# A change to a kernel

A Trainium2 kernel in raw Bass. Each change is traced through the code before it is run; then its result is given, and at the end why.

## The inputs

From the reference program:

~~~python
D_MODEL = 2048
BATCH = 1
SEQ = 256
DEPTH = 1
N_META = 16
BLOCK_Q = 128
D_MIX = D_MODEL
D_ATTN = D_MIX // 2
D_CONV = D_MIX - D_ATTN
ATTN_HEAD_DIM = 128
N_ATTN_HEADS = D_ATTN // ATTN_HEAD_DIM
CONV_GROUP_DIM = 128
N_CONV_GROUPS = D_CONV // CONV_GROUP_DIM
GROUP_DIM = 128
N_GROUPS = D_MIX // GROUP_DIM
CONV_WIDTH = 3
D_FF = -(-8 * D_MODEL // (3 * 256)) * 256
D_IN = 3 * D_ATTN + 3 * D_CONV + N_ATTN_HEADS
EPS = 1e-6
NEG = -1e30
GRID_W = 64
CTX_LEN = 256
MLA_HEADS = 8
MLA_NOPE = 128
MLA_ROPE = 64
MLA_V = 128
MLA_Q_RANK = 512
MLA_KV_RANK = 512
MLA_SCALE = (MLA_NOPE + MLA_ROPE) ** -0.5
ROPE_BASE = 10000.0
NA_HEADS = 4
NA_HEAD_DIM = 128
NA_KH = 8
NA_KW = 16
NA_SCALE = NA_HEAD_DIM ** -0.5
FN_GROUPS = 4
FN_CH = 128
MLA_WIDTH = MLA_HEADS * MLA_V
NA_WIDTH = NA_HEADS * NA_HEAD_DIM
FN_WIDTH = FN_GROUPS * FN_CH
MIX_WIDTH = MLA_WIDTH + NA_WIDTH + FN_WIDTH
IN_SPLITS = (MLA_Q_RANK, MLA_KV_RANK, MLA_ROPE, NA_WIDTH, NA_WIDTH, NA_WIDTH, FN_WIDTH)
def setup_inputs(seed=0):
    out = dict(first_inputs(seed))
    for name, value in second_inputs(seed + 1).items():
        if name != "x":
            out[name + "_2"] = value
    return out
def setup_inputs(seed=0):
    import zlib
    import numpy as np
    out = dict(_drawn_inputs(seed))
    spreads = {}
    factors = {'out_gain': 3.505,
     'norm_ffn': 4.808,
     'final_norm': 2.731,
     'g_attn_2': 8.0,
     'g_ffn_2': 4.315,
     'g_q_2': 8.0,
     'g_kv_2': 8.0,
     'na_rpb_2': 8.0,
     'conv_b_2': 4.97,
     'g_final_2': 2.781}
    for name, (base, spread) in spreads.items():
        noise = np.random.default_rng([zlib.crc32(name.encode()), seed]).standard_normal(out[name].shape)
        drawn = base * np.exp(spread * noise) if base else spread * noise
        out[name] = __import__('jax').numpy.asarray(drawn.astype(out[name].dtype))
    for name, factor in factors.items():
        out[name] = (out[name] * factor).astype(out[name].dtype)
    return out
~~~

## The kernel

This version passes the check below. Parts that the changes do not touch are left out, as marked.

~~~python
from contextlib import ExitStack
import numpy as np
import concourse.bass as bass
from concourse import mybir
F32 = mybir.dt.float32
F32R = mybir.dt.float32r
ALU = mybir.AluOpType
ACT = mybir.ActivationFunctionType
AX_X = mybir.AxisListType.X
P = 128
D = 2048
KT = D // P
# ... lines 13 to 15 left out
HEADS = 8
# ... lines 17 to 22 left out
NA_HEADS = 4
# ... lines 24 to 27 left out
HW = 256
# ... lines 29 to 35 left out
LAST_FIRST = (2, 3, 0, 1)
# ... lines 37 to 61 left out
LAYERS = ([Layer("kv1", 1, 8, 4, x_at=(12, 14, 15, 17, 18, 20, 22, 24, 25, 27, 28, 30)), Layer("f1", 1, 1, 2, tiles=1),
# ... lines 63 to 66 left out
          + [Layer("joint", 2, 2, 4, loop=False, x_at=(0, 1, 2, 3, 4, 4, 5, 5, 6, 6, 7, 7)), Layer("kr", 1, 1, 2, tiles=1),
             Layer("xonly", 3, 2, 4, loop=False, x_at=(0, 2, 4, 6)),
             Layer("vn", 1, 2, 4, tiles=4), Layer("uk", 1, 4, 1), Layer("uq", 1, 6, 1),
             Layer("uv", 1, 4, 1, tiles=4), Layer("out2", 4, 2, 4, loop=False)]
# ... lines 71 to 86 left out
LY = {_l.name: _l for _l in LAYERS}
# ... lines 88 to 111 left out
def build(nc, tokens, ctx_tokens, cols_d, tables1_d, tables2_d, stream, mod_stream, c_rows, na_bias_d, w_fnet_d, out):
    stack = ExitStack()
    with stack:
        def sem(name):
            return stack.enter_context(nc.semaphore(name))
# ... lines 117 to 152 left out
        tmp = at("tmp", [P, 4, HW], F32, o_work)
        sqb = at("sqb", [P, 2, 2, HW], F32, o_work + 4096)
# ... lines 155 to 195 left out
        kn_m = at("kn_m", [P, HEADS, 2 * NX], F32, o + 32768)
        vt_m = at("vt_m", [P, 4, 1024], F32, o + 49152)
# ... lines 198 to 219 left out
        ps = stack.enter_context(nc.psum_tensor("ps", [P, 8, 512], F32))
# ... lines 221 to 234 left out
        first_tokens_in = [sem(f"first_tokens_in{b}") for b in range(2)]
        first_raw_full, first_hi, first_lo, warm_zero = sem("first_raw_full"), sem("first_hi"), sem("first_lo"), sem("warm_zero")
        raw_full = [sem(f"raw_full{s}") for s in range(RING)]
        hi_done = sem("hi_done")
        lo_done = sem("lo_done")
        chunk_used = sem("chunk_used")
        tmp_ready = sem("tmp_ready")
        bank_free = sem("bank_free")
        res_done = sem("res_done")
        wm_full = [sem(f"wm_full{s}") for s in range(2)]
        wm_used = sem("wm_used")
        ctx_dot = sem("ctx_dot")
        mod_done = sem("mod_done")
        gm_done = sem("gm_done")
        sq_ready, sq_added = sem("sq_ready"), sem("sq_added")
        mix_hi, mix_lo, mix_row, k_scaled = sem("mix_hi"), sem("mix_lo"), sem("mix_row"), sem("k_scaled")
        stat_ready, std_ready, inv_ready, rstd_ready = sem("stat_ready"), sem("std_ready"), sem("inv_ready"), sem("rstd_ready")
        sum_sq, sum_added, tile0_done = sem("sum_sq"), sem("sum_added"), sem("tile0_done")
        gsum_step, rstd_copied, qsq_ready, kvsq_ready = sem("gsum_step"), sem("rstd_copied"), sem("qsq_ready"), sem("kvsq_ready")
        csq_ready, csq_added = sem("csq_ready"), sem("csq_added")
        kvsq_added, qsq_added = sem("kvsq_added"), sem("qsq_added")
        cxn_ready, cx_hi, cx_done = sem("cxn_ready"), sem("cx_hi"), sem("cx_done")
        xn_ready, xs_hi, xs_ready = sem("xn_ready"), sem("xs_hi"), sem("xs_ready")
        x_final = sem("x_final")
        hg_ready = sem("hg_ready")
        hu_hi, hu_ready, plain_scaled = sem("hu_hi"), sem("hu_ready"), sem("plain_scaled")
        f_act, f_dve, cq_psum, cq_ready = sem("f_act"), sem("f_dve"), sem("cq_psum"), sem("cq_ready")
        vt_ready, vtok_ready = sem("vt_ready"), sem("vtok_ready")
        s_ready, s_taken, max_ready, exp_ready = sem("s_ready"), sem("s_taken"), sem("max_ready"), sem("exp_ready")
        rsum_ready, p_ready = sem("rsum_ready"), sem("p_ready")
        pt_psum, pt_ready, o_ready, y_ready = sem("pt_psum"), sem("pt_ready"), sem("o_ready"), sem("y_ready")
        conv_u, conv_w0, conv_step, conv_sq = sem("conv_u"), sem("conv_w0"), sem("conv_step"), sem("conv_sq")
        gn_stat, conv_stat, gn_std, gn_r, gn_bc = sem("gn_stat"), sem("conv_stat"), sem("gn_std"), sem("gn_r"), sem("gn_bc")
        gn_y, gn_hi, gn_ready = sem("gn_y"), sem("gn_hi"), sem("gn_ready")
        sg_ready, hv_ready, hid_hi, hid_ready = sem("sg_ready"), sem("hv_ready"), sem("hid_hi"), sem("hid_ready")
        cv_step, pads_zero = sem("cv_step"), sem("pads_zero")
        na_bias_ready = sem("na_bias_ready")
        fn_a, fn_ab, fn_b, fn_sp, fn_c = sem("fn_a"), sem("fn_ab"), sem("fn_b"), sem("fn_sp"), sem("fn_c")
        y2_hi, y2_ready = sem("y2_hi"), sem("y2_ready")
        s2_ready, s2_half, max2_ready, nmax2_ready = sem("s2_ready"), sem("s2_half"), sem("max2_ready"), sem("nmax2_ready")
# ... lines 275 to 280 stand in the diff
        out_done = sem("out_done")
        NORMS = {"mix": (N1, KT), "ffn1": (NX, KT), "ctx": (NX, KT), "final1": (NX, KT), "attn2": (NX, KT),
                 "kv": (2 * NX, 4), "q": (NX, 4), "ffn2": (NX, KT), "final2": (NX, KT)}
        NTH = {name: i for i, name in enumerate(NORMS)}
        STAT = {name: NTH[name] - (NTH[name] > NTH["final1"]) for name in NORMS}
        def token_tiles(name):
            n = NORMS[name][0]
            return [(th, min(P, n - th * P)) for th in range(-(-n // P))]
        def token_columns(name):
            whole, rest = divmod(NORMS[name][0], P)
            return [(P, 0, whole)] + ([(rest, whole, whole + 1)] if rest else [])
        def unscaled(n):
            return hu[n // 8][:, n % 8]
        def ffn1_rows(k):
            return xnf[:, 1024 + k % 4 * NX:1024 + k % 4 * NX + NX]
        def ffn1_group(b):
            return xnf[:, 1024:1024 + 4 * NX].rearrange("p (a n) -> p a n", a=4), hs[:, 4 * b:4 * b + 4, 0, :], hs[:, 4 * b:4 * b + 4, 1, :]
        def xn_slots(name):
            return 8 * N1 // NORMS[name][0]
        def xn_tile(name, k):
            n = NORMS[name][0]
            return xnf[:, k % xn_slots(name) * n:k % xn_slots(name) * n + n]
        def tok_std(name):
            return tok[:, 4 * NTH[name]:4 * NTH[name] + 4]
        def tok_inv(name):
            return tok[:, 64 + 4 * NTH[name]:64 + 4 * NTH[name] + 4]
        SPLIT, n_split = {}, 0
        for name in ("ffn1", "attn2", "kv", "q", "ffn2"):
            SPLIT[name] = n_split
            n_split += NORMS[name][1]
        SUMS, ADD0, n_sum, n_add = {}, {}, 0, 0
        for name in ("out1", "dn1c", "out2", "dn2c"):
            SUMS[name], ADD0[name] = n_sum, n_add
            n_sum += LY[name].its * LY[name].halves + 1
            n_add += LY[name].its * LY[name].halves + 1 + (name in FOLDED) + 2 * (name in DIRECT)
        def final_half(ly, it, hf):
            return ly.name in SUMS and it == ly.its - 1 and hf == ly.halves - 1
        def direct(ly, it, hf):
            return ly.name in DIRECT or final_half(ly, it, hf)
        CONCAT, n_concat = {}, 0
# ... lines 321 to 350 left out
        def last_chunk(ly, it, hf):
            return ly.base + (hf + 1) * ly.c - 1 + it * ly.cpi
# ... lines 353 to 446 left out
        def _(act):
            def split_hi(v, slot, turn):
                act.wait_ge(raw_full[slot], 16 * (turn + 1))
                act.wait_ge(chunk_used, v + 1)
                act.activation(hi[:, slot, :], raw[:, slot, :], ACT.Copy).then_inc(hi_done, 1)
            def prepare(ly, it, hf, first=0, last=None):
                for j in range(first, ly.c if last is None else last):
                    a = ahead(ly, it, hf, j)
                    if a is not None:
                        split_hi(*a)
            def second_halves(ly, it, hf, chunk=None):
                act.wait_ge(chunk_used, (last_chunk(ly, it, hf) if chunk is None else chunk) + 5)
                for t in range(2):
                    bank = (2 * hf + t) % 4
                    act.activation(tmp[:, bank, :], ps[:, bank, NX:2 * NX], ACT.Copy).then_inc(tmp_ready, 1)
# ... lines 462 to 470 left out
            def norm_hi(name, dst, shift=None, after=None):
                for k in range(NORMS[name][1]):
                    act.wait_ge(xn_ready, SPLIT[name] + k + 1)
                    if shift is None:
                        act.activation(dst(k), xn_tile(name, k), ACT.Copy).then_inc(xs_hi, 1)
# ... lines 476 to 479 left out
            def first_tile(k):
                act.activation(xs1[:, k, 0, :], h[:, k, :], ACT.Copy, scale=col("norm_mix", k)).then_inc(mix_hi, 1)
# ... lines 482 to 497 left out
            act.wait_ge(chunk_used, 1)
            act.activation(hi[:, 0, 0:CW // 2], raw[:, 0, 0:CW // 2], ACT.Copy).then_inc(first_hi, 1)
# ... lines 500 to 503 left out
            act.activation(hi[:, 0, CW // 2:CW], raw[:, 0, CW // 2:CW], ACT.Copy).then_inc(hi_done, 1)
# ... lines 505 to 513 left out
            def take_plain(hf, chunk):
                act.wait_ge(bank_free, 4 + 2 * hf)
                act.wait_ge(chunk_used, chunk + 5)
                for t in range(2):
                    act.activation(z[:, 2 * hf + t, :], ps[:, (2 * hf + t) % 4, 0:N1], ACT.Copy).then_inc(bank_free, 1)
# ... lines 519 to 530 left out
            take_plain(2, last_chunk(kv, 0, 2))
# ... lines 532 to 537 left out
            take_plain(3, last_chunk(kv, 0, 3))
            prepare(kv, 0, 4, 0, 2)
            act.wait_ge(rstd_ready, NTH["mix"] + 1)
            act.activation(mix_r[:, :], ps[:, 5, 0:N1], ACT.Copy).then_inc(mix_row, 1)
            prepare(kv, 0, 4, 2)
            take_plain(4, last_chunk(kv, 0, 4))
            for hf in range(5, kv.halves):
                prepare(kv, 0, hf)
                take_plain(hf, last_chunk(kv, 0, hf))
# ... lines 547 to 553 left out
            act.activation(pick[0:HEADS, :], ident[0:HEADS, 0:HEADS], ACT.Copy)
            for n in range(16):
                prepare(LY["q1"], 0, n // 4, n % 4, n % 4 + 1)
                if n == 9:
                    act.wait_ge(f_dve, 5)
                    act.activation(flr[0:HEADS, 0, :], fl[0:HEADS, 2, :], ACT.Copy).then_inc(f_act, 1)
                if n % 2 == 0 and n < 12:
# ... lines 561 to 563 left out
                    act.activation(vtok[0:rows, i % 3, 512 * (i // 3):512 * (i // 3) + 512], ps[0:rows, 4 + i % 2, :],
                                   ACT.Copy, scale=tok_inv("mix")[0:rows, i % 3:i % 3 + 1]).then_inc(vtok_ready, 1)
# ... lines 566 to 571 left out
            def normalised(hd):
                for qt in range(2):
                    u = 2 * hd + qt
                    act.wait_ge(rsum_ready, u + 1)
                    act.activation(p1[:, hd % 2, qt, :], p1[:, hd % 2, qt, :], ACT.Copy, scale=att[:, 2, u:u + 1])\
                       .then_inc(p_ready, 1)
            def take_pt(hd):
                act.wait_ge(pt_psum, hd + 1)
                act.activation(pt1[:, 0:2, :], ps[:, 6, :].rearrange("p (k n) -> p k n", k=2), ACT.Copy)
                act.activation(pt1[0:NM, 2, :], ps[0:NM, 7, 0:NX], ACT.Copy).then_inc(pt_ready, 1)
            def take_y(hd):
                act.wait_ge(o_ready, hd + 1)
                act.activation(z[:, 16 + hd, NM:N1], ps[:, 7, NX:2 * NX], ACT.Copy)
# ... lines 585 to 587 left out
            def conv_first(hf):
                kind, g = conv_half(hf)
                if kind == "u":
                    act.wait_ge(conv_u, g + 1)
                    act.activation(z[:, 40 + g, 0:NX], z[:, 32 + g, NM - 2:N1 - 2], ACT.Copy, scale=col("conv1", g)).then_inc(conv_w0, 1)
# ... lines 593 to 601 left out
            def gn_high(b):
                act.wait_ge(gn_y, 4 * b + 4)
                out_ = ysh[:, 4 * b:4 * b + 4, 0, :] if b < 2 else ysc[:, 4 * b - 8:4 * b - 4, 0, :]
                act.activation(out_, gx[:, b % 2 * 4:b % 2 * 4 + 4, :], ACT.Copy).then_inc(gn_hi, 1)
# ... lines 606 to 634 left out
            def plain_hi(n):
                act.activation(unscaled(n)[:, 0, :], hx[:, n, :], ACT.Copy, scale=col("norm_ffn", n)).then_inc(hu_hi, 1)
            def gained(n):
                act.activation(hg[:, n, :], hx[:, n, :], ACT.Copy, scale=gm[:, 2, n:n + 1]).then_inc(hg_ready, 1)
            def final_gained(n):
                act.activation(hg_final[:, n, :], hx[:, n, :], ACT.Copy, scale=col("g_final", n)).then_inc(fin_gained, 1)
# ... lines 641 to 696 left out
            def ffn1_hi(b):
                act.wait_ge(xn_ready, 4 * b + 4)
                rows, part_hi, _ = ffn1_group(b)
                act.activation(part_hi, rows, ACT.Copy).then_inc(xs_hi, 4)
            def gated(ly, gate_src, gate_step, before_last=None):
                part = ly.name == "up1s"
                def body(it):
# ... lines 704 to 724 left out
                    for t in range(2):
                        n = HID[ly.name] + it * 2 + t
                        act.wait_ge(hv_ready, n + 1)
                        act.activation(hid[:, bass.ds(it * 2 + t + ly.tile0, 1), 0, :].rearrange("p a n -> p (a n)"), hv[:, t, :],
                                       ACT.Copy).then_inc(hid_hi, 1)
# ... lines 730 to 792 left out
            def latents(it, hf):
                if (it, hf) == (0, 1):
                    token_std("kv")
                if (it, hf) == (1, 0):
                    act.wait_ge(rstd_ready, NTH["kv"] + 1)
                    act.activation(rstd[:, :], ps[:, 6, :], ACT.Copy).then_inc(rstd_copied, 1)
# ... lines 799 to 803 left out
                if (it, hf) == (2, 0):
                    act.wait_ge(rstd_ready, NTH["q"] + 1)
                    act.activation(rstd_q, ps[:, 5, 0:NX], ACT.Copy).then_inc(rstd_copied, 1)
            residual(LY["xonly"], after_first=latents)
            def exps2(first, hd, scale, local):
                for qt in range(2):
                    u = 2 * (first + hd) + qt
                    if local:
                        act.wait_ge(s2_ready, u + 1)
                        act.activation(p2[:, hd % 2, qt, NX:2 * NX], ps[:, score_bank2(hd, qt, local), NX:2 * NX], ACT.Copy,
                                       scale=scale).then_inc(s2_half, 1)
                for qt in range(2):
                    u = 2 * (first + hd) + qt
                    act.wait_ge(nmax2_ready, u + 1)
                    src = p2[:, hd % 2, qt, :] if local else ps[:, score_bank2(hd, qt, local), :]
                    act.activation(p2[:, hd % 2, qt, :], src, ACT.Exp, bias=att[:, 0, u % 16:u % 16 + 1],
                                   scale=1.0 if local else scale,
                                   accum_out=att[:, 1, u % 16:u % 16 + 1]).then_inc(exp2_ready, 1)
            def take_pt2(n):
                act.wait_ge(pt2_psum, n + 1)
                if n >= 1:
                    act.wait_ge(o2_ready, n)
                for qt in range(2):
                    ins = act.activation(pt2[:, :, qt * P:qt * P + P],
                                         ps[:, 6 + qt, :].rearrange("p (k n) -> p k n", k=4), ACT.Copy)
                ins.then_inc(pt2_ready, 1)
            def take_y2(first, hd, local):
                act.wait_ge(o2_ready, first + hd + 1)
                y = ysb[:, hd, 0, :] if local else ysa[:, hd, 0, :]
                act.activation(y, ps[:, mix_bank2(hd, local), 0:NX], ACT.Copy).then_inc(y2_hi, 1)
            def latent_hi(name, src, dst):
                for k in range(4):
                    act.wait_ge(xn_ready, SPLIT[name] + k + 1)
                    act.activation(dst[:, k, 0, :], src[:, k, :], ACT.Copy).then_inc(xs_hi, 1)
            ly = LY["vn"]
            prepare(ly, 0, 0)
            prepare(ly, 0, 1, 0, 1)
            exps2(0, 0, NA_SCALE, True)
            prepare(ly, 0, 1, 1, 2)
            latent_hi("kv", zj, ckvs)
            prepare(ly, 0, 1, 2)
            for hd in range(NA_HEADS):
                take_pt2(hd)
                if hd >= 1:
                    prepare(LY["uk"], 0, hd - 1)
                if hd + 1 < NA_HEADS:
                    exps2(0, hd + 1, NA_SCALE, True)
# ... lines 851 to 857 stand in the diff
            def fourier_y(g):
                act.wait_ge(fn_c, g + 1)
                act.activation(ysb[:, 4 + g, 0, :], ps[:, 7, 0:NX], ACT.Copy).then_inc(y2_hi, 1)
            for hf in range(LY["uq"].halves):
                second_halves(LY["uq"], 0, hf)
                if hf in (2, 4):
                    fourier_y(hf // 2 - 1)
                if hf in (0, 2, 4):
                    fourier_ab(hf // 2)
# ... lines 867 to 877 stand in the diff
            for hd in range(2, HEADS):
                exps2(NA_HEADS, hd, MLA_SCALE, False)
                take_y2(NA_HEADS, hd - 2, False)
                take_pt2(NA_HEADS + hd - 1)
            take_y2(NA_HEADS, HEADS - 2, False)
            take_pt2(NA_HEADS + HEADS - 1)
            take_y2(NA_HEADS, HEADS - 1, False)
            load_sqrt()
            act.wait_ge(gm_done, 4)
            residual(LY["out2"], sums=True)
            token_std("ffn2")
            prepare(LY["out2"], LY["out2"].its - 1, 1, 3)
            act.wait_ge(mod_done, 1 + MOD_TILES)
            def ffn2_hi(first, tiles):
                for k in range(first, first + tiles):
                    act.wait_ge(xn_ready, SPLIT["ffn2"] + k + 1)
                    act.activation(hs[:, k, 0, :], hg[:, k, :], ACT.Identity, bias=mod[:, M_SHIFT2 + k:M_SHIFT2 + k + 1]).then_inc(xs_hi, 1)
            ly = LY["up2s"]
            ffn2_hi(0, 8)
            prepare(ly, 0, 0, 0, 2)
            ffn2_hi(8, 4)
            prepare(ly, 0, 0, 2, 3)
            ffn2_hi(12, 4)
            prepare(ly, 0, 0, 3)
            prepare(ly, 0, 1, 0, 2)
            second_halves(ly, 0, 0, ly.base + 6)
            prepare(ly, 0, 1, 2, 3)
            second_halves(ly, 0, 1)
            prepare(ly, 0, 1, 3)
            for t in range(2):
                act.wait_ge(cv_step, 5 + t)
                act.activation(sg[:, t, :], cv[:, t, 2, :], ACT.Silu).then_inc(sg_ready, 1)
            for t in range(2):
                act.wait_ge(hv_ready, HID["up2s"] + t + 1)
                act.activation(hid[:, t, 0, :], hv[:, t, :], ACT.Copy).then_inc(hid_hi, 1)
            for part in "abc":
                ly = LY["up2" + part]
                gated(ly, lambda t: cv[:, t, 2, :],
                      lambda it, t, ly=ly: (cv_step, (HID[ly.name] - HID["up2s"]) * 6 + it * 12 + 5 + t))
                if part == "c":
# ... lines 918 to 921 left out
            for q in range(4):
                act.wait_ge(fin_psum, q + 1)
                act.activation(y_final[:, 0, q * 4 * P:q * 4 * P + 4 * P], ps[:, OUT_BANKS[q][0], :], ACT.Copy,
                               scale=tok_inv("final2")[:, 0:1]).then_inc(fin_half[0], 1)
        @block.tensor
        def _(pe):
# ... lines 928 to 931 left out
            def wide(ly, it, hf, xs, x_ready=None, width=HW, after_chunk=None):
# ... lines 933 to 936 left out
            def wide_chunk(ly, it, hf, j, xs, x_ready=None, width=HW, banks_ready=None, turn=None):
# ... lines 938 to 958 left out
                ins.then_inc(chunk_used, 1)
            def piece(ly, it, hf, j, n, xs, x_ready=None, width=HW, first_bank=None, turn=None, col0=0, used=True,
# ... lines 961 to 984 left out
                if used:
                    ins.then_inc(chunk_used, 1)
            def triple(ly, it, hf, n, xs, x_ready=None, width=HW, first_bank=None):
                for j in range(ly.c):
                    piece(ly, it, hf, j, n, xs, x_ready, width, first_bank)
            def by_token(ly, hf, xs, banks, order=None, after_first=None):
                for j in range(ly.c):
                    slot = weights(ly, 0, hf, j)
                    for t, bank in enumerate(banks):
                        for k in range(4):
                            kt = 4 * (j if order is None else order[j]) + k
                            w = slice(k * HW, k * HW + HW)
                            x_hi, x_lo = xs(kt, t)
                            acc_ = ps[:, bank, 0:HW]
# ... lines 999 to 1002 left out
                    ins.then_inc(chunk_used, 1)
# ... lines 1004 to 1041 left out
            def first_piece():
                pe.wait_ge(bank_free, 2)
                for part in range(2):
# ... lines 1045 to 1048 left out
                    for t in range(2):
                        for kt in (2 * part, 2 * part + 1):
                            pe.wait_ge(mix_lo, kt + 1)
                            w = slice(kt * HW + t * P, kt * HW + t * P + P)
# ... lines 1053 to 1056 left out
                ins.then_inc(chunk_used, 1)
# ... lines 1058 to 1267 left out
                for hf in range(ly.halves):
                    wide(ly, it, hf, lambda kt: (hs2[:, 0, kt, :, :], hs2[:, 0, kt, 0, :]))
                    latents(it, hf)
            def tokens_of(kt, t):
                x = hs2[:, t // 2, kt, :, (t % 2) * P:(t % 2) * P + P]
                return x[:, 0, :], x[:, 1, :]
            def scores2(first, hd, terms_of, local):
                for qt in range(2):
                    u = 2 * (first + hd) + qt
                    if hd >= 2 or hd >= 1 and local:
                        pe.wait_ge(exp2_ready, u - 1 if local else u - 3)
                    terms = terms_of(hd, qt)
                    for i, (q, k) in enumerate(terms):
                        ins = pe.matmul(ps[:, score_bank2(hd, qt, local), :], q, k, start=i == 0, stop=i == len(terms) - 1)
                    ins.then_inc(s2_ready, 1)
            def transposed2(n, hd):
                pe.wait_ge(p2_ready, 2 * n + 2)
                if n >= 1:
                    pe.wait_ge(pt2_ready, n)
                for qt in range(2):
                    for kt in range(4):
                        ins = pe.transpose(ps[:, 6 + qt, kt * P:kt * P + P],
                                           p2[:, hd % 2, qt, kt * P:kt * P + P], ident)
                ins.then_inc(pt2_psum, 1)
            def mix2(first, hd, values, y0, local):
                pe.wait_ge(pt2_ready, first + hd + 1)
                if hd >= 2:
                    pe.wait_ge(y2_ready, y0 + hd - 1)
                for kt in range(4):
                    ins = pe.matmul(ps[:, mix_bank2(hd, local), 0:NX], values[:, kt, hd * P:hd * P + P], pt2[:, kt, :],
                                    start=kt == 0, stop=kt == 3)
                ins.then_inc(o2_ready, 1)
            def local_scores(hd):
                scores2(0, hd, lambda hd, qt: [(zx[:, 4 + hd, qt * P:qt * P + P], zj[:, 4 + hd, :])], True)
            def first_scores():
                pe.wait_ge(bank_free, LY["vn"].tbase + 4 + 4)
                local_scores(0)
            pe.wait_ge(rstd_copied, 2)
            by_token(LY["vn"], 0, tokens_of, range(4, 8))
            pe.wait_ge(bank_free, LY["vn"].tbase + 4)
# ... lines 1308 to 1313 stand in the diff
                transposed2(hd, hd)
                if hd + 1 < NA_HEADS:
                    local_scores(hd + 1)
                    if hd == 0:
                        pe.wait_ge(bank_free, LY["uk"].tbase + 4)
                    mix2(0, hd, vn, 0, True)
                keys(hd)
            mix2(0, NA_HEADS - 1, vn, 0, True)
            def fourier_features(g):
                if g >= 1:
                    pe.wait_ge(fn_ab, g)
                for lt in range(2):
                    ins = pe.matmul(ps[:, 4 + lt, 0:2 * P], zx[:, 8 + g, lt * P:lt * P + P], tab("dft_c"),
                                    start=True, stop=True)
                ins.then_inc(fn_a, 1)
            def fourier_tokens(g):
                pe.wait_ge(fn_ab, g + 1)
                if g >= 1:
                    pe.wait_ge(fn_sp, g)
                n = 0
                for part, table in ((0, dft_lc), (1, dft_ls)):
                    for lt in range(2):
                        ins = pe.matmul(ps[:, 6, 0:NX], ab[:, g % 2, lt, part * P:part * P + P], table[:, lt, :],
                                        start=n == 0, stop=n == 3)
                        n += 1
                ins.then_inc(fn_b, 1)
            def fourier_out(g):
                pe.wait_ge(fn_sp, g + 1)
                if g >= 1:
                    pe.wait_ge(y2_ready, NA_HEADS + g)
                pe.matmul(ps[:, 7, 0:NX], wfn[:, g, :], sp[:, g % 2, :], start=True, stop=True).then_inc(fn_c, 1)
            def queries(hf):
                wide(LY["uq"], 0, hf, pair_of(cqs), lambda kt: (xs_ready, SPLIT["q"] + kt + 1))
            def rotations():
                pe.wait_ge(bank_free, LY["uq"].tbase + 4 + 4)
                pe.wait_ge(y2_ready, NA_HEADS + 2)
                for j in range(4):
                    pe.matmul(ps[:, 4 + j // 2, (j % 2) * NX:(j % 2) * NX + NX], tab("swap"), qr_m[:, j, :],
                              start=True, stop=True)
# ... lines 1353 to 1361 stand in the diff
            queries(1)
            fourier_tokens(0)
            queries(2)
            fourier_out(0)
            fourier_features(1)
            queries(3)
            fourier_tokens(1)
            queries(4)
            fourier_out(1)
            fourier_features(2)
            queries(5)
            fourier_tokens(2)
            rotations()
            values(0)
            pe.wait_ge(rot_step, 3)
            fourier_out(2)
            fourier_features(3)
            values(1)
            fourier_tokens(3)
            values(2)
            fourier_out(3)
            def latent_scores(hd):
                scores2(NA_HEADS, hd, lambda hd, qt: [(qn_m[:, hd, qt * P:qt * P + P], kn_m[:, hd, :]),
                                                      (qr_m[:, hd // 2, qt * P:qt * P + P], krm[hd % 2][:, :])], False)
            def latent_mix(hd):
                mix2(NA_HEADS, hd, vt_m, FN_GROUPS + NA_HEADS, False)
            def mixed(kt):
                y = ysb[:, kt] if kt < 8 else ysa[:, kt - 8]
                return y[:, :, :], y[:, 0, :]
            def out_chunk(j):
                wide_chunk(LY["out2"], 0, 0, j, mixed, lambda kt: (y2_ready, kt + 1),
                           banks_ready=lambda t: (y2_ready, FN_GROUPS + NA_HEADS + HEADS - 3 + t))
            pe.wait_ge(rope_ready, 6)
            latent_scores(0)
            values(3)
            pe.wait_ge(y2_ready, FN_GROUPS + NA_HEADS)
            transposed2(NA_HEADS, 0)
            pe.wait_ge(bank_free, LY["out2"].tbase + 2)
# ... lines 1400 to 1405 stand in the diff
                if hd + 2 < HEADS:
                    latent_scores(hd + 2)
                else:
                    out_chunk(hd + 2 - HEADS)
                latent_mix(hd)
            for j in (2, 3):
                out_chunk(j)
            ly = LY["out2"]
            for it in range(ly.its):
                for hf in range(ly.halves):
                    if final_half(ly, it, hf):
                        triple(ly, it, hf, NX, lambda kt: (mixed(kt)[0][:, 0, :], mixed(kt)[0][:, 1, :]))
                    elif (it, hf) != (0, 0):
                        wide(ly, it, hf, mixed)
            def bridge(n):
                for _ in range(n):
                    pe.matmul(ps[:, 6, 0:NX], ident, tabs[:, 0:NX], start=True, stop=True)
            residual_stats("out2", "ffn2")
            bridge(2)
            spread("ffn2", 5)
            bridge(4)
            for turn, (hf, j) in enumerate(KV_ORDER):
                wide_chunk(LY["up2s"], 0, hf, j, pair_of(hs), (lambda kt: (xs_ready, SPLIT["ffn2"] + kt + 1)) if hf == 0 else None,
                           turn=turn)
            for part in "abc":
                gated_part("2", part, SPLIT["ffn2"])
                down_part("2", part)
            def by_token_final(first, tiles):
                for k in range(first, first + tiles):
                    pe.wait_ge(fin_gained, k + 1)
                    for th in range(2):
                        ins = pe.transpose(ps[:, OUT_BANKS[k // 4][th], k % 4 * P:k % 4 * P + P],
                                           hg_final[:, k, th * P:th * P + P], ident)
                    if k % 4 == 3:
                        ins.then_inc(fin_psum, 1)
            def first_final():
                pe.wait_ge(bank_free, LY["dn2c"].tbase + LY["dn2c"].its * LY["dn2c"].tpi + 2)
                by_token_final(0, 2)
            residual_stats("dn2c", "final2", before_last=first_final)
# ... lines 1445 to 1450 left out
        def _(dve):
# ... lines 1452 to 1488 left out
            def prepare(ly, it, hf, first=0, last=None):
                for j in range(first, ly.c if last is None else last):
                    a = ahead(ly, it, hf, j)
                    if a is not None:
                        split_lo(a[0], a[1])
                    for m, (where, _, _) in enumerate(ly.dots):
                        if where == hf * ly.c + j:
                            mod_dot(ly, it, m)
# ... lines 1497 to 1532 left out
            dve.memset(att[:, 1, :], 0.0).then_inc(chunk_used, RING)
# ... lines 1534 to 1597 left out
            dve.wait_ge(chunk_used, last_chunk(LY["f1"], 0, 0) + 5)
# ... lines 1599 to 1615 left out
            for hf in range(ly.halves):
# ... lines 1617 to 1628 left out
                dve.wait_ge(chunk_used, last_chunk(ly, 0, hf) + 5)
# ... lines 1630 to 1632 left out
            def conv_input(hf):
# ... lines 1634 to 1636 left out
                dve.wait_ge(chunk_used, last_chunk(LY["conv1"], 0, hf) + 5)
# ... lines 1638 to 1653 left out
            def conv_output(hf):
                g = conv_half(hf)[1]
                dve.wait_ge(chunk_used, last_chunk(LY["conv1"], 0, hf) + 5)
# ... lines 1657 to 1728 left out
            def residual(ly, gate=None, sums=False, gsums=False, before=None, after=None, finish=None, free=None):
                halves = ly.its * ly.halves
                def add_direct(it, hf, last):
                    if final_half(ly, it, hf):
                        dve.wait_ge(tile0_done, list(SUMS).index(ly.name) + 1)
                    else:
                        dve.wait_ge(chunk_used, last + 5)
                    for t in range(2):
                        if t == 1:
                            dve.wait_ge(chunk_used, last + 5)
# ... lines 1739 to 1762 left out
                def body(it):
                    for hf in range(ly.halves):
# ... lines 1765 to 1781 left out
                        if final_half(ly, it, hf):
                            if ly.name in FOLDED:
                                fold_sums()
                            add_direct(it, hf, last_chunk(ly, it, hf))
# ... lines 1786 to 1794 left out
                        if ly.name in DIRECT:
                            add_direct(it, hf, last_chunk(ly, it, hf))
# ... lines 1797 to 1984 left out
            def straight(ly, dst, n):
                def body(it):
                    for hf in range(ly.halves):
# ... lines 1988 to 1993 left out
                        dve.wait_ge(chunk_used, last_chunk(ly, it, hf) + 5)
# ... lines 1995 to 2054 left out
                           .then_inc(nmax2_ready, 1)
                    else:
                        dve.wait_ge(max2_ready, 2 * hd + qt + 1)
                        dve.tensor_scalar(att[:, 0, u % 16:u % 16 + 1], att[:, 2, u % 16:u % 16 + 1], scale, None, ALU.mult)\
                           .then_inc(nmax2_ready, 1)
            def normalised2(first, hd):
                for qt in range(2):
                    u = 2 * (first + hd) + qt
                    dve.wait_ge(exp2_ready, u + 1)
                    dve.reciprocal(att[:, 2, u % 16:u % 16 + 1], att[:, 1, u % 16:u % 16 + 1]).then_inc(rsum2_ready, 1)
                for qt in range(2):
                    u = 2 * (first + hd) + qt
                    dve.wait_ge(rsum2_ready, u + 1)
                    dve.tensor_scalar(p2[:, hd % 2, qt, :], p2[:, hd % 2, qt, :], att[:, 2, u % 16:u % 16 + 1], None, ALU.mult)\
                       .then_inc(p2_ready, 1)
            def rest(hd, y0, local):
                y = ysb[:, hd] if local else ysa[:, hd]
                dve.wait_ge(y2_hi, y0 + hd + 1)
                dve.tensor_tensor(y[:, 1, :], ps[:, mix_bank2(hd, local), 0:NX], y[:, 0, :].bitcast(F32), ALU.subtract)\
                   .then_inc(y2_ready, 1)
            ly = LY["vn"]
            def take_values(hf):
                dve.wait_ge(chunk_used, last_chunk(ly, 0, hf) + 5)
                for t in range(4):
                    dve.tensor_copy(vn[:, t, hf * HW:hf * HW + HW], ps[:, 4 * (1 - hf) + t, 0:HW]).then_inc(bank_free, 1)
            prepare(ly, 0, 0, 0, 1)
            window = tab("na_mask").rearrange("p (a n) -> p a n", a=1).to_broadcast([P, 32, 64])
            flat = na[:, :, :, :].rearrange("p h q (a n) -> p (h q a) n", n=64)
            dve.wait_ge(late_in, 160)
            dve.tensor_tensor(flat, flat, window, ALU.add).then_inc(na_bias_ready, 1)
            prepare(ly, 0, 0, 1, 3)
            take_values(0)
            prepare(ly, 0, 0, 3)
            prepare(ly, 0, 1, 0, 1)
            dve.wait_ge(na_bias_ready, 1)
            peaks(0, 0, NA_SCALE, True)
            normalised2(0, 0)
            prepare(ly, 0, 1, 1, 3)
            latent_lo("kv", zj, ckvs)
            take_values(1)
# ... lines 2095 to 2102 stand in the diff
                    normalised2(0, hd + 1)
                    rest(hd, 0, True)
                if hd == 2:
                    latent_lo("q", zx, cqs)
                take_keys(hd)
                if hd + 1 < NA_HEADS:
                    prepare(LY["uk"], 0, hd)
            rest(NA_HEADS - 1, 0, True)
            prepare(LY["uk"], 0, NA_HEADS - 1)
            def fourier_y(g):
                dve.wait_ge(y2_hi, NA_HEADS + g + 1)
                dve.tensor_tensor(ysb[:, 4 + g, 1, :], ps[:, 7, 0:NX], ysb[:, 4 + g, 0, :].bitcast(F32), ALU.subtract)\
                   .then_inc(y2_ready, 1)
            def fourier_sp(g):
                dve.wait_ge(fn_b, g + 1)
                if g >= 2:
                    dve.wait_ge(fn_c, g - 1)
                dve.tensor_copy(sp[:, g % 2, :], ps[:, 6, 0:NX]).then_inc(fn_sp, 1)
            for hf in range(LY["uq"].halves):
                if hf in (2, 4):
                    fourier_sp(hf // 2 - 1)
                for t in range(2):
                    add_half(LY["uq"], 0, hf, t, qr_m[:, 2 * hf + t, :] if hf < 2 else qn_m[:, 2 * hf - 4 + t, :])
                if hf in (2, 4):
                    fourier_y(hf // 2 - 1)
                prepare(LY["uq"], 0, hf)
            fourier_sp(2)
            for half in range(2):
                dve.memset(krm[half][:, :], 0.0).then_inc(krm_zero, 1)
            cos = tab("cos")
            sin = tab("sin")
            cos4 = cos.rearrange("p (a n) -> p a n", a=1).to_broadcast([P, 4, NX])
            sin2 = sin.rearrange("p (a n) -> p a n", a=1).to_broadcast([P, 2, NX])
            dve.wait_ge(rot_psum, 1)
            dve.wait_ge(bank_free, LY["uq"].tbase + 4 + 12)
            for j in range(2):
                dve.tensor_tensor(rot[:, 1, 2 * j:2 * j + 2, :], ps[:, 4 + j, :].rearrange("p (a n) -> p a n", a=2), sin2,
                                  ALU.mult).then_inc(rot_step, 1)
            dve.tensor_tensor(tmp[:, 1, :], ps[:, 7, 0:NX], sin, ALU.mult).then_inc(rot_step, 1)
            dve.tensor_tensor(rot[:, 0, :, :], qr_m[:, :, :], cos4, ALU.mult).then_inc(rot_step, 1)
            dve.tensor_tensor(tmp[:, 0, :], kr[:, 0:NX], cos, ALU.mult).then_inc(rot_step, 1)
            dve.wait_ge(rot_step, 4)
            dve.tensor_tensor(qr_m[:, :, :], rot[:, 0, :, :], rot[:, 1, :, :], ALU.add).then_inc(rope_ready, 1)
            dve.wait_ge(rot_step, 5)
            dve.wait_ge(krm_zero, 2)
            for half, rows in ((0, slice(0, 64)), (1, slice(64, 128))):
                dve.tensor_tensor(krm[half][rows, 0:NX], tmp[rows, 0, :], tmp[rows, 1, :], ALU.add).then_inc(rope_ready, 1)
                dve.tensor_copy(krm[half][rows, NX:2 * NX], kr[rows, NX:2 * NX]).then_inc(rope_ready, 1)
            dve.wait_ge(rope_ready, 5)
# ... lines 2152 to 2159 stand in the diff
            take_latent_values(1)
            fourier_sp(3)
            prepare(LY["uv"], 0, 1)
            take_latent_values(2)
            prepare(LY["uv"], 0, 2)
            fourier_y(3)
            peaks(NA_HEADS, 0, MLA_SCALE, False)
            normalised2(NA_HEADS, 0)
            take_latent_values(3)
            prepare(LY["uv"], 0, 3)
            for hd in range(1, HEADS):
                peaks(NA_HEADS, hd, MLA_SCALE, False)
                normalised2(NA_HEADS, hd)
                if hd >= 2:
                    rest(hd - 2, FN_GROUPS + NA_HEADS, False)
            for hd in (HEADS - 2, HEADS - 1):
                rest(hd, FN_GROUPS + NA_HEADS, False)
            residual(LY["out2"], gate=M_GATE1, sums=True, free=(y2_ready, FN_GROUPS + NA_HEADS + HEADS))
            dve.memset(pad[:, :, 0:1], 0.0).then_inc(pads_zero, 1)
            dve.memset(pad[:, :, NX + 1:NX + 2], 0.0).then_inc(pads_zero, 1)
            token_inv("ffn2")
            def ffn2_scaled(first, tiles):
                rs = ps[:, 5, 0:NX].rearrange("p (a n) -> p a n", a=1).to_broadcast([P, tiles, NX])
                dve.wait_ge(hg_ready, first + tiles)
                dve.tensor_tensor(hg[:, first:first + tiles, :], hg[:, first:first + tiles, :], rs, ALU.mult)\
                   .then_inc(xn_ready, tiles)
            def ffn2_lo(k):
                dve.wait_ge(xs_hi, SPLIT["ffn2"] + k + 1)
                dve.scalar_tensor_tensor(hs[:, k, 1, :], hg[:, k, :], mod[:, M_SHIFT2 + k:M_SHIFT2 + k + 1],
                                         hs[:, k, 0, :].bitcast(F32), ALU.add, ALU.subtract).then_inc(xs_ready, 1)
            dve.wait_ge(rstd_ready, NTH["ffn2"] + 1)
            dve.wait_ge(xs_ready, SPLIT["ffn2"])
            ffn2_scaled(0, 1)
            ffn2_scaled(1, 1)
            ffn2_lo(0)
            ffn2_scaled(2, 2)
            for k in range(1, 4):
                ffn2_lo(k)
            ffn2_scaled(4, 4)
# ... lines 2199 to 2291 left out
def kernel(**inputs):
# ... lines 2293 to 2324 left out
    w_vn = np.concatenate([w_vn[:4], w_vn[[4 + j for j in LAST_FIRST]]])
    ffn2 = feed_forward(up2[:, :F], up2[:, F:], a["w_down_2"][0])
    ffn2[0] = np.concatenate([ffn2[0][[4 * hf + j for hf, j in KV_ORDER]], ffn2[0][8:]])
    w_out2 = chunks(a["w_out_2"][0]).reshape(-1, 4, P, CW)[:, list(LAST_FIRST)].reshape(-1, P, CW)
# ... lines 2329 to 2381 left out
~~~

## The check

Each version is built for the chip and then run in the instruction-level simulator with its race detector on. The run must end, and the outputs must be finite and agree with the reference within bounds. A version can fail by a data race, a semaphore race, a deadlock, NaN or inf, wrong values, a read of memory that it has not written, or a refusal by the build. The simulator fills memory that was never written with NaN and refuses most reads of bytes that still belong to an earlier tile.

## Change 1, to the kernel above

~~~diff
--- before.py
+++ after.py
@@ -275,6 +275,7 @@
         s2_bias = sem("s2_bias")
         exp2_ready, rsum2_ready, p2_ready = sem("exp2_ready"), sem("rsum2_ready"), sem("p2_ready")
         pt2_psum, pt2_ready, o2_ready = sem("pt2_psum"), sem("pt2_ready"), sem("o2_ready")
+        keys_taken, values_taken = sem("keys_taken"), sem("values_taken")
         rot_psum, rot_step, rope_ready, krm_zero = sem("rot_psum"), sem("rot_step"), sem("rope_ready"), sem("krm_zero")
         fin_gained, fin_psum = sem("fin_gained"), sem("fin_psum")
         fin_half = [sem("fin_half0"), sem("fin_half1")]
@@ -851,7 +852,13 @@
                 take_y2(0, hd, True)
                 if hd == 2:
                     latent_hi("q", zx, cqs)
+                act.wait_ge(chunk_used, last_chunk(LY["uk"], 0, hd) + 5)
+                act.activation(kn_m[:, 2 * hd + 1, :], ps[:, 3, :], ACT.Copy).then_inc(keys_taken, 1)
             prepare(LY["uk"], 0, NA_HEADS - 1)
+            def take_latent_values(g):
+                act.wait_ge(chunk_used, last_chunk(LY["uv"], 0, g) + 5)
+                for t in LAST_FIRST[2:]:
+                    act.activation(vt_m[:, t, g * HW:g * HW + HW], ps[:, t, 0:HW], ACT.Copy).then_inc(values_taken, 1)
             def fourier_ab(g):
                 act.wait_ge(fn_a, g + 1)
                 act.activation(ab[:, g % 2, :, :], ps[:, 4:6, 0:2 * P], ACT.Copy).then_inc(fn_ab, 1)
@@ -867,11 +874,12 @@
                 prepare(LY["uq"], 0, hf)
             fourier_y(2)
             fourier_ab(3)
-            prepare(LY["uv"], 0, 0)
-            prepare(LY["uv"], 0, 1)
-            prepare(LY["uv"], 0, 2)
+            for g in range(3):
+                take_latent_values(g)
+                prepare(LY["uv"], 0, g)
             fourier_y(3)
             exps2(NA_HEADS, 0, MLA_SCALE, False)
+            take_latent_values(3)
             prepare(LY["uv"], 0, 3)
             take_pt2(NA_HEADS)
             exps2(NA_HEADS, 1, MLA_SCALE, False)
@@ -1308,6 +1316,8 @@
             by_token(LY["vn"], 1, tokens_of, range(4), LAST_FIRST, first_scores)
             def keys(hd):
                 pe.wait_ge(bank_free, LY["uk"].tbase + 2 * hd + 4)
+                if hd >= 1:
+                    pe.wait_ge(keys_taken, hd)
                 triple(LY["uk"], 0, hd, 2 * NX, lambda kt: (ckvs[:, kt, 0, :], ckvs[:, kt, 1, :]),
                        lambda kt: (xs_ready, SPLIT["kv"] + kt + 1), first_bank=2)
             for hd in range(NA_HEADS):
@@ -1353,9 +1363,12 @@
                 pe.matmul(ps[:, 7, 0:NX], tab("swap"), kr[:, 0:NX], start=True, stop=True).then_inc(rot_psum, 1)
             def values(g):
                 pe.wait_ge(bank_free, LY["uv"].tbase + 4 * g + 4)
+                if g >= 1:
+                    pe.wait_ge(values_taken, 2 * g)
                 by_token(LY["uv"], g, lambda kt, t: (ckvs[:, kt, 0, t * P:t * P + P], ckvs[:, kt, 1, t * P:t * P + P]), range(4))
             pe.wait_ge(late_in, 160)
             pe.wait_ge(y2_ready, NA_HEADS - 1)
+            pe.wait_ge(keys_taken, NA_HEADS)
             queries(0)
             pe.wait_ge(y2_ready, NA_HEADS)
             fourier_features(0)
@@ -1400,6 +1413,7 @@
             latent_scores(1)
             latent_scores(2)
             pe.wait_ge(bank_free, LY["out2"].tbase + 4)
+            pe.wait_ge(values_taken, 8)
             latent_mix(0)
             for hd in range(1, HEADS):
                 transposed2(NA_HEADS + hd, hd)
@@ -2095,8 +2109,7 @@
             prepare(ly, 0, 1, 3)
             def take_keys(hd):
                 dve.wait_ge(chunk_used, last_chunk(LY["uk"], 0, hd) + 5)
-                for t in range(2):
-                    dve.tensor_copy(kn_m[:, 2 * hd + t, :], ps[:, 2 + t, :]).then_inc(bank_free, 1)
+                dve.tensor_copy(kn_m[:, 2 * hd, :], ps[:, 2, :]).then_inc(bank_free, 2)
             for hd in range(NA_HEADS):
                 if hd + 1 < NA_HEADS:
                     peaks(0, hd + 1, NA_SCALE, True)
@@ -2152,8 +2165,8 @@
             dve.memset(att[:, 1, :], 0.0).then_inc(rope_ready, 1)
             def take_latent_values(g):
                 dve.wait_ge(chunk_used, last_chunk(LY["uv"], 0, g) + 5)
-                for t in LAST_FIRST:
-                    dve.tensor_copy(vt_m[:, t, g * HW:g * HW + HW], ps[:, t, 0:HW]).then_inc(bank_free, 1)
+                for t, banks in ((2, 1), (3, 3)):
+                    dve.tensor_copy(vt_m[:, t, g * HW:g * HW + HW], ps[:, t, 0:HW]).then_inc(bank_free, banks)
             take_latent_values(0)
             fourier_y(2)
             prepare(LY["uv"], 0, 0)
~~~

### Trace

1. The hunks, in order.
 - Semaphores `keys_taken` and `values_taken` are added.
 - ACT, head loop: waits for `uk` chunk hd, copies PSUM bank 3 to `kn_m[:, 2*hd+1]`, incs `keys_taken`. A new ACT `take_latent_values(g)` copies banks `LAST_FIRST[2:]` to `vt_m`, incs `values_taken`.
 - ACT, after the `uq` loop: takes of groups 0, 1, 2 before each `prepare(uv)`, and group 3 after `exps2(NA_HEADS, 0, ...)`.
 - PE `keys(hd)`: waits `keys_taken >= hd` from hd 1.
 - PE `values(g)`: waits `values_taken >= 2g` from g 1; `keys_taken >= 4` before `queries(0)`.
 - PE: `values_taken >= 8` before `latent_mix(0)`.
 - DVE `take_keys`: bank 2 only, `bank_free` +2.
 - DVE `take_latent_values`: banks 2 and 3 only, `bank_free` +1 and +3.

2. Coverage of data. `LAST_FIRST = (2, 3, 0, 1)`, so `LAST_FIRST[2:]` is (0, 1). ACT takes t = 0, 1 and DVE t = 2, 3, so all four `vt_m` tiles are written for each g. Keys: DVE writes rows 0, 2, 4, 6 of `kn_m` from bank 2, and ACT rows 1, 3, 5, 7 from bank 3. These match the old `2*hd + t` from bank `2 + t`. Nothing is left unwritten.

3. `bank_free` totals. The old keys gave 1+1 per head and the new ones give 2. The old values gave 4 per group and the new ones 1+3. At group boundaries the counts are unchanged: `values(1)` waits `uv.tbase + 8`, reached at 4+1+3; `values(3)` waits `uv.tbase + 16`, reached after three groups.

4. Does a waiter use an intermediate count? `out2.tbase` is `uv.tbase + 16` (four halves, four tiles). `pe.wait_ge(bank_free, LY["out2"].tbase + 2)` means uv+18. Group 3 moves the count from 16 to 17 after t=2 and to 20 after t=3. The wait passes only after bank 3 is read, and bank 2 was read before it, since the Trainium skill calls the VectorE queue strict FIFO and this increment rides on the later instruction. The old count of 18 stood for the same banks 2 and 3.

5. Can `latent_scores(1)` or `(2)` now touch banks 0 or 1 early, since ACT may still be reading them? In the old order count 18 left banks 0 and 1 untaken, and both score calls stood before the wait for +4. The body of `score_bank2` is left out, but the old wait for count 18 released only banks 2 and 3 for these two calls. The count of 20 now also satisfies `out2.tbase + 4` without saying anything of banks 0 and 1; the added `pe.wait_ge(values_taken, 8)` supplies that before `latent_mix(0)`. Four groups times two increments is 8. Closed.

6. Bank reuse by keys. `keys(1)` overwrites banks 2 and 3: `bank_free` covers DVE's bank 2 and `keys_taken >= 1` covers ACT's bank 3. `keys(3)` waits `keys_taken >= 3`. After the last head, `queries(0)` and later write the low banks; `pe.wait_ge(keys_taken, NA_HEADS)` stands before it. The same wait orders ACT's `kn_m` rows before PE reads them in `latent_scores`. DVE's rows are ordered by the later `bank_free` waits.

7. Collisions while reading. During a key take ACT reads bank 3 and DVE bank 2; during a value take ACT reads 0, 1 and DVE 2, 3. The Trainium skill puts a collision at the same bank and quadrant, so these pairs do not meet. PE after `keys(hd)` issues transposes into banks 6 and 7, scores and the mix. `keys` is held to banks 2 and 3, and local heads were already interleaved with undrained keys. After `values(0)` PE writes bank 7, then 4 and 5. After `values(1)` it writes bank 6. None is among 0 to 3.

8. Does the key loop deadlock? First trip: ACT runs `take_pt2(0)`, `exps2(0, 1, ...)`, `take_y2(0, 0)`, then waits for `keys(0)`. PE trip 0 is `transposed2(0)`, `local_scores(1)`, `mix2(0)`, `keys(0)`, so every event ACT needs precedes `keys(0)`. Middle trip hd=2: ACT does `latent_hi("q")` before the new wait, and DVE's `latent_lo("q")` needs only that. PE `keys(2)` needs `keys_taken` 2 from ACT trip 1. Last trip: PE has `transposed2(3)`, `keys(3)`, then `mix2(3)`. ACT does `take_y2(0, 3)`, which waits for `mix2(3)`, and only then the key copy. `keys(3)` needs `keys_taken` 3 from ACT trip 2, so no cycle forms. DVE's `prepare(uk, 0, hd)` needs hi parts that ACT makes in trip hd+1 after `take_pt2(hd+1)`; that needs `normalised2(0, hd+1)`, earlier on DVE. Closed.

9. Does the value sequence deadlock? ACT runs `fourier_y(2)`, `fourier_ab(3)`, take 0. PE runs `values(0)`, `fourier_out(2)`, `fourier_features(3)`, `values(1)`. ACT's prerequisites fn_c 3 and fn_a 4 precede `values(1)`, so `values_taken` reaches 2. Take 1 yields 4 for `values(2)`; between them PE's `fourier_tokens(3)` needs fn_ab 4, already given, and fn_sp 3. DVE's `fourier_sp(3)` then follows fn_b 4. Take 2 yields 6 for `values(3)`. ACT `fourier_y(3)` needs `fourier_out(3)`, issued after `values(2)`. `exps2(NA_HEADS, 0)` needs `latent_scores(0)`, issued before `values(3)`. Take 3 comes after `values(3)`, and before `take_pt2(NA_HEADS)`, whose transpose PE issues after `values(3)`. `exps2(NA_HEADS, 1)` follows take 3, so the `latent_mix` wait for 8 does not depend on it.

10. Weight ring. `uv` has one chunk per half and the ring distance is 4 by `+ 5` against `chunk_used`. `prepare(uv, 0, g)` therefore readies an `out2` chunk, not the next `uv` chunk. Delaying it behind a take cannot starve `values(g+1)`. DVE's matching lo splits simply wait longer.

11. Timing of ACT's first `vt_m` write. DVE formerly wrote `vt_m` only after the rope work; ACT may write tiles 0 and 1 while DVE is still past `rot_step` 3, on `rot`, `qr_m`, `kr` and `krm`. Does `vt_m` share bytes with any? `vt_m` is at `o + 49152`, directly after `kn_m`; `tmp` is at `o_work`. The placements of `rot` and `kr` are left out. `qr_m` and `krm` are read by `latent_scores` after `values(0)` and must live beside `vt_m`. No printed line shows an overlap, so this stays an unproved risk. Earlier users of those bytes are ordered through PE: ACT waits on `chunk_used`, and PE's `values(0)` waits on `bank_free` past the whole of `uq`.

12. Legality and semaphores. ACT reads PSUM fp32 and writes SBUF fp32 with `ACT.Copy`, a form used elsewhere. Increments above one appear in passing code, such as `.then_inc(xs_hi, 4)`. `keys_taken` and `values_taken` are raised by ACT alone and never cleared; in this region `bank_free` is raised by DVE alone. No semaphore race follows.

13. Weighing. Every read of banks 0, 1 and 3 by ACT has a matching PE wait before the next write, and both `kn_m` and `vt_m` are complete before PE reads them. The riskiest access is ACT's read of banks 0 and 1 in group 3, closed by `pe.wait_ge(values_taken, 8)`. The only residue is the unprinted placement of `rot` against `vt_m`. The expected result is that the version passes.

Verdict before the run: it passes the check (chance of passing: 82 in 100).

### Result

The version passed the check. It also gave the right result on a Trainium2 chip.

## Why change 1 passed

A near version failed with a semaphore race:

~~~text
SemaphoreRace: PE (I-12179) waits for semaphore $124 bank_free >= 268, which can be met by DVE (I-17305) (incremented it to 267), DVE (I-17306) (incremented it to 268) and also by Activation (I-3646) (incremented it to 269), Activation (I-3647) (incremented it to 270): on hardware the wait may pass after either.
~~~

From that version to this one (the hunks that bear on the fault; 3 others are left out):

~~~diff
--- before.py
+++ after.py
@@ -276,4 +276,5 @@
         exp2_ready, rsum2_ready, p2_ready = sem("exp2_ready"), sem("rsum2_ready"), sem("p2_ready")
         pt2_psum, pt2_ready, o2_ready = sem("pt2_psum"), sem("pt2_ready"), sem("o2_ready")
+        keys_taken, values_taken = sem("keys_taken"), sem("values_taken")
         rot_psum, rot_step, rope_ready, krm_zero = sem("rot_psum"), sem("rot_step"), sem("rope_ready"), sem("krm_zero")
         fin_gained, fin_psum = sem("fin_gained"), sem("fin_psum")
@@ -853,10 +854,10 @@
                     latent_hi("q", zx, cqs)
                 act.wait_ge(chunk_used, last_chunk(LY["uk"], 0, hd) + 5)
-                act.activation(kn_m[:, 2 * hd + 1, :], ps[:, 3, :], ACT.Copy).then_inc(bank_free, 1)
+                act.activation(kn_m[:, 2 * hd + 1, :], ps[:, 3, :], ACT.Copy).then_inc(keys_taken, 1)
             prepare(LY["uk"], 0, NA_HEADS - 1)
             def take_latent_values(g):
                 act.wait_ge(chunk_used, last_chunk(LY["uv"], 0, g) + 5)
                 for t in LAST_FIRST[2:]:
-                    act.activation(vt_m[:, t, g * HW:g * HW + HW], ps[:, t, 0:HW], ACT.Copy).then_inc(bank_free, 1)
+                    act.activation(vt_m[:, t, g * HW:g * HW + HW], ps[:, t, 0:HW], ACT.Copy).then_inc(values_taken, 1)
             def fourier_ab(g):
                 act.wait_ge(fn_a, g + 1)
@@ -1408,4 +1414,5 @@
             latent_scores(2)
             pe.wait_ge(bank_free, LY["out2"].tbase + 4)
+            pe.wait_ge(values_taken, 8)
             latent_mix(0)
             for hd in range(1, HEADS):
@@ -2159,6 +2166,6 @@
             def take_latent_values(g):
                 dve.wait_ge(chunk_used, last_chunk(LY["uv"], 0, g) + 5)
-                for t in LAST_FIRST[:2]:
-                    dve.tensor_copy(vt_m[:, t, g * HW:g * HW + HW], ps[:, t, 0:HW]).then_inc(bank_free, 1)
+                for t, banks in ((2, 1), (3, 3)):
+                    dve.tensor_copy(vt_m[:, t, g * HW:g * HW + HW], ps[:, t, 0:HW]).then_inc(bank_free, banks)
             take_latent_values(0)
             fourier_y(2)
~~~

The easiest place to break is group 3 of `uv`. Before `latent_scores(1)`, PE waits for `bank_free` at `LY["out2"].tbase + 2`, a count inside the group that must mean banks 2 and 3 are read.

In the near version DVE and ACT both raised `bank_free`, twice each per group. Its message has a wait for 268 that DVE's increments to 267 and 268 can meet, and so can ACT's to 269 and 270. Two and two fits a `vt_m` group starting at 266, so likely group 3 and this wait. The message states the fault: a wait that increments of either engine can meet may pass after either, when those it did not count are ordered neither after the wait nor after those it counted. ACT's two could then stand in for DVE's unread banks.

Here ACT raises only `values_taken` and `keys_taken` in these takes. DVE carries the full count with `for t, banks in ((2, 1), (3, 3))`: group 3 goes from 16 to 17 to 20 above `uv.tbase`, so 18 is met only by the bank 3 copy. That copy follows bank 2's on a queue the Trainium skill calls strict FIFO. Banks 0 and 1 have their own wait, `pe.wait_ge(values_taken, 8)`, four groups times two, before `latent_mix(0)`. The version passed the check and gave the right result on the chip.

The trace in hindsight. The forecast was right. Step 4 decided it with the counts 16, 17 and 20, together with step 12, which has `bank_free` raised by DVE alone in this region; the near version failed on exactly that point.

Some steps rest on left-out lines: the `tbase` values in step 4, `score_bank2` in step 5, and `ahead` in step 10. Step 7 lists PE writes beside the takes but omits `latent_scores(0)`, whose banks are also unprinted. The result settles the doubt of step 11 about `rot` and `vt_m` as far as this run goes: no race was reported.

To carry over. When part of a set of PSUM reads moves to a second engine, a safe way is to give that engine its own semaphore (a shared one also serves if every increment that a wait does not count, from either engine, is ordered after that wait or after the increments that wait counts), and recount every wait on the old one, above all a wait that falls inside a group rather than at its end.
